# A change to a kernel

A Trainium2 kernel in raw Bass. Each change is traced through the code before it is run; then its result is given, and at the end why.

## The inputs

From the reference program:

~~~python
D_MODEL = 1024
BATCH = 1
SEQ = 512
DEPTH = 2
N_MIXERS = 3
D_FF = 2816
LN_EPS = 1e-5
ALPHA = (2 * DEPTH) ** 0.25
BETA = (8 * DEPTH) ** -0.25
GRID_W = 64
NA_HEADS = 16
NA_HEAD_DIM = D_MODEL // NA_HEADS
NA_ROWS = 8
NA_COLS = 16
NA_QB = 16
HGRN_HEAD_DIM = 128
HGRN_HEADS = D_MODEL // HGRN_HEAD_DIM
HGRN_CHUNK = 64
S5_GROUP_CH = 16
S5_STATE = 64
S5_GROUPS = D_MODEL // S5_GROUP_CH
S5_GROUP_BLOCK = 16
N_NA_LAYERS = (DEPTH + N_MIXERS - 1) // N_MIXERS
N_HGRN_LAYERS = (DEPTH + N_MIXERS - 2) // N_MIXERS
N_S5_LAYERS = (DEPTH + N_MIXERS - 3) // N_MIXERS
kernel_name = 'hybrid_na_hgrn2_s5_macaron_deepnorm_encoder'
_drawn_inputs = setup_inputs
def setup_inputs(seed: int = 0) -> dict:
    key = jax.random.key(seed)
    ks = jax.random.split(key, 24)
    d = D_MODEL
    def nrm(k, shape, s):
        return jax.random.normal(k, shape, jnp.float32) * s
    s5_shape = (N_S5_LAYERS, 2, S5_GROUPS, S5_STATE)
    n_idx = jnp.arange(S5_STATE, dtype=jnp.float32)
    return {
        'x': nrm(ks[0], (BATCH, SEQ, d), 1.0),
        'c': nrm(ks[1], (BATCH, d), 1.0),
        'ada_w': nrm(ks[2], (DEPTH, d, 9 * d), d ** -0.5),
        'ada_b': nrm(ks[3], (DEPTH, 9 * d), 0.01),
        'ln_g': 1.0 + nrm(ks[4], (DEPTH, 3, d), 0.01),
        'ln_b': nrm(ks[5], (DEPTH, 3, d), 0.01),
        'ffn_w_in': nrm(ks[6], (DEPTH, 2, d, 2 * D_FF), d ** -0.5),
        'ffn_w_out': nrm(ks[7], (DEPTH, 2, D_FF, d), BETA * D_FF ** -0.5),
        'na_w_qkv': nrm(ks[8], (N_NA_LAYERS, d, 3 * d), d ** -0.5),
        'na_rpb': nrm(ks[9], (N_NA_LAYERS, NA_HEADS, 2 * NA_ROWS - 1, 2 * NA_COLS - 1), 0.1),
        'na_w_out': nrm(ks[10], (N_NA_LAYERS, d, d), BETA * d ** -0.5),
        'hgrn_w_in': nrm(ks[11], (N_HGRN_LAYERS, d, 5 * d), d ** -0.5),
        'hgrn_lb_logits': nrm(ks[12], (2, DEPTH, d), 0.1),
        'hgrn_norm_g': 1.0 + nrm(ks[13], (N_HGRN_LAYERS, d), 0.01),
        'hgrn_w_out': nrm(ks[14], (N_HGRN_LAYERS, d, d), BETA * d ** -0.5),
        's5_a_re': -0.5 + nrm(ks[15], s5_shape, 0.01),
        's5_a_im': math.pi * n_idx + nrm(ks[16], s5_shape, 0.01),
        's5_log_dt': jax.random.uniform(ks[17], (N_S5_LAYERS, 2, S5_GROUPS), jnp.float32, math.log(1e-3), math.log(1e-1)),
        's5_b_re': nrm(ks[18], (N_S5_LAYERS, S5_GROUPS, S5_STATE, S5_GROUP_CH), (2 * S5_GROUP_CH) ** -0.5),
        's5_b_im': nrm(ks[19], (N_S5_LAYERS, S5_GROUPS, S5_STATE, S5_GROUP_CH), (2 * S5_GROUP_CH) ** -0.5),
        's5_c_re': nrm(ks[20], (N_S5_LAYERS, S5_GROUPS, S5_GROUP_CH, S5_STATE), S5_STATE ** -0.5),
        's5_c_im': nrm(ks[21], (N_S5_LAYERS, S5_GROUPS, S5_GROUP_CH, S5_STATE), S5_STATE ** -0.5),
        's5_d': nrm(ks[22], (N_S5_LAYERS, d), 1.0),
        's5_w_out': nrm(ks[23], (N_S5_LAYERS, d, 2 * d), BETA * d ** -0.5),
    }
def setup_inputs(seed=0):
    import zlib
    import numpy as np
    out = dict(_drawn_inputs(seed))
    spreads = {}
    factors = {'ada_b': 7.337, 'na_rpb': 8.0, 'hgrn_lb_logits': 8.0, 'hgrn_norm_g': 8.0}
    for name, (base, spread) in spreads.items():
        noise = np.random.default_rng([zlib.crc32(name.encode()), seed]).standard_normal(out[name].shape)
        drawn = base * np.exp(spread * noise) if base else spread * noise
        out[name] = jnp.asarray(drawn.astype(out[name].dtype))
    for name, factor in factors.items():
        out[name] = (out[name] * factor).astype(out[name].dtype)
    return out
~~~

## The kernel

This version passes the check below. Parts that the changes do not touch are left out, as marked.

~~~python
from contextlib import ExitStack
import concourse.bass as bass
from concourse import mybir
class Phase:
    def __init__(self, kind, iters, body, kt, ffn=None, layer=None, sub=None, half=None, tile0=0, mixer=None, last=False,
                 per_tile=1, ln=None):
        self.kind, self.iters, self.body, self.kt = kind, iters, body, kt
        self.ffn, self.layer, self.sub, self.half, self.tile0 = ffn, layer, sub, half, tile0
        self.mixer, self.last, self.per_tile, self.ln = mixer, last, per_tile, ln
        self.ada = None
class AdaRide:
    def __init__(self, n, ride0, layer, half0, start=0):
        self.n, self.ride0, self.layer, self.half0, self.start = n, ride0, layer, half0, start
P = 128
# ... lines 15 to 22 left out
T = 512
# ... lines 24 to 31 left out
GRID = 64
ROWS = T // GRID
NA_HEADS = 16
HD = D // NA_HEADS
QB = 16
CB = GRID // QB
KW = 32
KEYS = ROWS * KW
KEY_START = [0, 8, 24, 32]
# ... lines 41 to 49 left out
CH = 64
# ... lines 51 to 53 left out
PIPELINED = ("na", "hg")
# ... lines 55 to 72 left out
class Semaphores:
    def __init__(self, sem):
# ... lines 75 to 134 left out
        self.mean_rows = sem("mean_rows")
        self.fin_scaled = sem("fin_scaled")
        self.fin_ready = [sem(f"fin_ready{h}") for h in range(8)]
        self.out_done = sem("out_done")
        self.tab_zero = sem("tab_zero")
        self.tab_init = sem("tab_init")
        self.tab_in = sem("tab_in")
        self.bias_done = sem("bias_done")
        self.mask_done = sem("mask_done")
        self.q_ready = sem("q_ready")
        self.k_ready = sem("k_ready")
# ... lines 146 to 151 stand in the diff
        self.exp_done = sem("exp_done")
        self.inv_done = sem("inv_done")
        self.p_ready = sem("p_ready")
        self.pt_mm = sem("pt_mm")
        self.pt_ready0 = sem("pt_ready0")
        self.pt_ready1 = sem("pt_ready1")
        self.pv_mm = sem("pv_mm")
        self.o_copied = sem("o_copied")
        self.o_hi_done = sem("o_hi_done")
        self.o_ready = sem("o_ready")
        self.ev_done = sem("ev_done")
# ... lines 163 to 201 left out
def plan_phases():
# ... lines 203 to 205 left out
    for ffn in range(4):
        layer, sub = ffn // 2, ffn % 2
        for half, pairs in enumerate(HALF_PAIRS):
            add(kind="in", ffn=ffn, layer=layer, sub=sub, half=half, iters=pairs // 2, body=4, kt=KT, tile0=half * HALF_PAIRS[0])
            add(kind="out", ffn=ffn, layer=layer, sub=sub, half=half, iters=KT // 2, body=4, kt=pairs // 2, tile0=half * HALF_PAIRS[0],
                last=half == 1, per_tile=2, ln=[0, 2, 3, 5][ffn])
        if ffn == 0:
            add(kind="na", iters=NA_HEADS // 2, body=3, kt=KT)
            add(kind="out", ffn=None, mixer="na", iters=KT // 4, body=4, kt=KT, last=True, per_tile=1, ln=1)
        if ffn == 2:
            add(kind="hg", iters=HEADS, body=5, kt=KT)
            add(kind="out", ffn=None, mixer="hg", iters=KT // 4, body=4, kt=KT, last=True, per_tile=1, ln=4)
    half, ride = [4, 0], 0
    for m, (n, layer, start) in enumerate(((0, 0, 1), (1, 0, 0), (2, 0, 0), (6, 1, 1), (7, 1, 0), (8, 1, 0), (11, 1, 0))):
        phases[n].ada = AdaRide(m, ride - start, layer, half[layer] - start, start)
# ... lines 221 to 225 left out
    for n, ph in enumerate(phases):
        ph.n = n
        ph.u0, ph.p0, ph.y0, ph.t0 = unit, pair, otile, stat
        ph.uses, ph.last_user = list(uses), list(last_user)
        for s in range(ph.body):
            uses[s] += ph.iters
            last_user[s] = unit + (ph.iters - 1) * ph.body + s
        unit += ph.iters * ph.body
# ... lines 234 to 241 left out
def build(nc, x_in, c_in, ada_w, ada_b, ln_g, ln_b, ffn_w_in, ffn_w_out, na_w_qkv, na_rpb, na_w_out,
# ... lines 243 to 245 left out
    with ctx:
        def sb(name, shape, dt=F32, where=ctx):
            return where.enter_context(nc.sbuf_tensor(name, shape, dt))
# ... lines 249 to 262 left out
        ident = sb("ident", [P, P])
# ... lines 264 to 281 left out
        reg = ExitStack()
# ... lines 283 to 286 left out
        reg = ExitStack()
# ... lines 288 to 291 left out
            g32 = [sb(f"g32_{i}", [P, T], where=reg) for i in range(2)]
            ada_all = sb("ada_all", [P, KT, HM], where=reg)
            ada_raw = [ada_all[:, 2 * i:2 * i + 2, :] for i in range(4)]
            acc = sb("acc", [P, D], where=reg)
            acc_out = sb("acc_out", [P, D], where=reg)
            squares = sb("squares", [P, HM], where=reg)
            ride_sums = sb("ride_sums", [P, MAX_RIDES, HT, P // SQ], where=reg)
            pick = sb("pick", [P, SQ], where=reg)
            sb("ride_gap", [P, MAX_RIDES * P - HM - MAX_RIDES * HT * (P // SQ) - SQ], where=reg)
        reg = ExitStack()
        with reg:
            ona_hi = sb("ona_hi", [P, KT, T], F32R, where=reg)
# ... lines 304 to 310 stand in the diff
            p_sb = [sb(f"p_sb{i}", [P, CB, KEYS], where=reg) for i in range(2)]
            p_key = [sb(f"p_key{i}", [P, CB * 2, P], where=reg) for i in range(2)]
            mask = sb("mask", [P, 3, ROWS, KW], where=reg)
            gate = sb("gate", [P, 2], where=reg)
            p_max = [sb(f"p_max{i}", [P, CB], where=reg) for i in range(2)]
            p_neg = [sb(f"p_neg{i}", [P, CB], where=reg) for i in range(2)]
            p_sum = [sb(f"p_sum{i}", [P, CB], where=reg) for i in range(2)]
            p_inv = [sb(f"p_inv{i}", [P, CB], where=reg) for i in range(2)]
        reg = ExitStack()
        with reg:
            ohg_hi = sb("ohg_hi", [P, KT, T], F32R, where=reg)
            ohg_lo = sb("ohg_lo", [P, KT, T], F32R, where=reg)
# ... lines 323 to 347 left out
            on = h32[1]
            kk_tok = [zsum, qsum]
            qg = [sq, mean]
        xg = ada_all
        gain_in = [s_tmp[h][0:3, :] for h in range(2)]
        gain_hi = [h_lo[0:3, 4 + h, :] for h in range(2)]
        gain_off = [acc_out[0:3, h * HM:(h + 1) * HM] for h in range(2)]
        gain3 = [h_lo[0:3, h, :] for h in range(2)]
        mean_hi = h_lo[0:3, 2, :]
        mean3 = h_lo[0:3, 3, :]
        def last_shift(h):
            return g32[h % 2][:]
# ... lines 360 to 365 stand in the diff
        block = ctx.enter_context(nc.Block())
        win = ffn_w_in.rearrange("l s (k p) n -> l s p k n", p=P)
        wqkv = na_w_qkv.rearrange("l (k p) n -> l p k n", p=P)
        wna = na_w_out.rearrange("l (k p) n -> l p k n", p=P)
        whg = hgrn_w_in.rearrange("l (k p) (c n) -> l p k c n", p=P, n=D)
        whgo = hgrn_w_out.rearrange("l (k p) n -> l p k n", p=P)
        wout = ffn_w_out.rearrange("l s (k p) n -> l s p k n", p=P)
        ada = ada_w.rearrange("l (k p) n -> l k p n", p=P)
        def unit_of(ph, i, s):
            return ph.u0 + ph.body * i + s
        def source(ph, i, s):
            if ph.kind == "in":
                col = (ph.tile0 + s // 2) * P + (F if s % 2 else 0)
                return win[ph.layer, ph.sub, :, :, bass.ds(i * (2 * P) + col, P)]
            if ph.kind == "na":
                return wqkv[0, :, :, bass.ds(i * P + s * D, P)]
            if ph.kind == "hg":
                return whg[0, :, :, HG_COL[s], bass.ds(i * P if HG_COL[s] else i * 2 * HD, P)]
            if ph.ffn is None:
                w = wna if ph.mixer == "na" else whgo
                return w[0, :, :, bass.ds(i * (4 * P) + s * P, P)]
            k0 = ph.tile0 + (s % 2) * ph.kt
            return wout[ph.layer, ph.sub, :, k0:k0 + ph.kt, bass.ds(i * (2 * P) + (s // 2) * P, P)]
        def slot_free(eng, sem, ph, i, s):
            if isinstance(i, int) and i == 0:
                if ph.last_user[s] is not None:
                    eng.wait_ge(sem, ph.last_user[s] + 1)
            else:
                eng.wait_ge(sem, unit_of(ph, i, s) - ph.body + 1)
        def lot(ph, i, s):
            return i * 16 + 16 * (ph.uses[s] + 1)
        def drive(eng, convert, finish, end, after, ride=None, tail=None, gather=None):
            for n, ph in enumerate(phases):
                def steps(i):
                    for s in range(ph.body):
                        if ph.kind == "na" or s == 1 and ph.ada is not None and isinstance(i, int) and ph.ada.start == 1:
# ... lines 402 to 406 left out
                        if ride is not None and ph.ada is not None:
                            if s == 2:
                                gather(ph, i - 1)
                            if isinstance(i, int) and ph.ada.start == 1:
                                if s > 0:
                                    ride(ph, i, s - 1)
                                if s == ph.body - 1:
# ... lines 414 to 417 left out
                first = 1
                if ph.kind in PIPELINED:
                    steps(1)
                    steps(2)
                    first = 3
                if ph.ada is not None and ph.ada.start == 1:
                    steps(1)
                    first = 2
                if ph.mixer is not None:
                    steps(1)
                else:
                    with eng.Fori(first, ph.iters) as i:
                        steps(i)
                nxt = phases[n + 1] if n + 1 < len(phases) else None
                if tail is not None and ph.mixer is not None:
                    tail(ph, nxt)
                for s in range(0 if tail is not None and ph.mixer is not None else max(ph.body, 4)):
                    if nxt is not None and s < min(nxt.body, 4) and not (ph.last and s == 3):
                        convert(nxt, 0, s)
                    if s < ph.body:
                        finish(ph, ph.iters - 1, s)
                    if ride is not None and ph.ada is not None and s == 2:
                        gather(ph, ph.iters - 1)
                    if ride is not None and nxt is not None and nxt.ada is not None and nxt.ada.start == 0 and s < 4:
# ... lines 442 to 444 left out
                if nxt is not None and nxt.body == 5:
# ... lines 446 to 453 left out
        def _(sp):
            def load(ph, i, s):
                slot_free(sp, S.w_lo_done, ph, i, s)
                if ph.kind == "hg" and s == 4 and isinstance(i, int):
                    sp.wait_ge(S.unit_done, ph.u0)
                sp.dma_start(raw[s][:, 0:ph.kt, :], source(ph, i, s)).then_inc(S.w_loaded[s], 16)
            def ada_loads(ph, i, s):
                ride = i + ph.ada.ride0
                if not (isinstance(ride, int) and ride == 0):
                    if s == 3:
                        sp.wait_ge(S.acc_out_ready, ride + BOOT_Q)
                    else:
                        sp.wait_ge(S.ada_step, (ride - 1) * (KT - 1) + (BOOT_STEPS + 2 * s + 2))
                sp.dma_start(ada_raw[s], ada[ph.ada.layer, 2 * s:2 * s + 2, :, bass.ds((i + ph.ada.half0) * HM, HM)].rearrange("k p n -> p k n")
                             ).then_inc(S.ada_loaded[s], 16)
            def tab_loads(i):
                for hp in range(2):
                    if not isinstance(i, int):
                        sp.wait_ge(S.bias_done, i * 2 + hp - 1)
# ... lines 473 to 478 stand in the diff
                if q == 0:
                    b, dst = row, boot[row][:]
                else:
                    b = (q - 1) * 4 + row // 2
                    dst = boot[b][:, (row % 2) * HM:(row % 2 + 1) * HM]
                    if row == 0 and q == 1:
                        sp.wait_ge(S.ada_step, 4)
                    elif row == 0:
                        sp.wait_ge(S.acc_out_ready, 1)
                sp.dma_start(dst.rearrange("p (m c) -> p m c", m=2), src).then_inc(S.boot_loaded[b], 16)
            def x_load(h):
                c = slice(h * HM, (h + 1) * HM)
                sp.dma_start(x_tok[:, :, c], x_in[0, :, c].rearrange("(t p) d -> p t d", p=P)).then_inc(S.x_loaded[h], 16)
            sp.dma_start(vrow[40:48, 2, :], c_in.rearrange("b (r p) -> (b r) p", p=P)).then_inc(S.c_in, 16)
            sp.dma_start(vrow[0:8, 2, :], hgrn_norm_g.rearrange("l (r p) -> (l r) p", p=P)).then_inc(S.c_in, 16)
            sp.dma_start(vrow[8:40, 2, :], hgrn_lb_logits.rearrange("a l (r p) -> (a l r) p", p=P)).then_inc(S.c_in, 16)
# ... lines 495 to 497 left out
            sp.dma_start(vrow[0:72, 0, :], ada_b[0].rearrange("(r p) -> r p", p=P)).then_inc(S.small_in, 16)
            sp.dma_start(vrow[0:72, 1, :], ada_b[1].rearrange("(r p) -> r p", p=P)).then_inc(S.small_in, 16)
            sp.dma_start(vrow[72:120, 0, :], ln_g.rearrange("l s (r p) -> (l s r) p", p=P)).then_inc(S.small_in, 16)
            sp.dma_start(vrow[72:120, 1, :], ln_b.rearrange("l s (r p) -> (l s r) p", p=P)).then_inc(S.small_in, 16)
            for row in range(4, 8):
                boot_load(0, row)
            for s in range(4):
                load(phases[0], 0, s)
            x_load(1)
            for row in range(8):
                boot_load(1, row)
            for row in range(8):
                boot_load(2, row)
            sp.wait_ge(S.tab_zero, 1)
            sp.dma_start(table[:].rearrange("h r c -> (h r) c").rearrange("(a b) c -> a (b c)", b=2), zsum[:, 0:2 * TAB_C]).then_inc(S.tab_init, 16)
            sp.wait_ge(S.tab_init, 16)
            sp.dma_start(table[:, 0:RPB_R, 16:16 + RPB_C], na_rpb[0]).then_inc(S.tab_in, 16)
            for n, ph in enumerate(phases):
                if ph.kind == "na":
                    sp.wait_ge(S.tab_in, 16)
                    sp.wait_ge(S.unit_done, ph.u0)
                    tab_loads(0)
                if ph is phases[-1]:
                    sp.wait_ge(S.g_ready, phases[n - 1].p0 + 2 * phases[n - 1].iters)
                with sp.Fori(1, ph.iters) as i:
                    for s in range(ph.body):
                        load(ph, i, s)
                        if ph.ada is not None:
# ... lines 526 to 531 stand in the diff
                        load(nxt, 0, s)
                    if nxt is not None and nxt.ada is not None and nxt.ada.start == 0:
# ... lines 534 to 539 stand in the diff
                    sp.dma_start(dst, row.to_broadcast([3 if src is ln_g else P, HM])).then_inc(S.fin_in, 16)
            for h in (0, 2, 1, 3, 4, 5, 6, 7):
                sp.wait_ge(S.fin_ready[h], 1)
                sp.dma_start(out[0, (h // 2) * P:(h // 2 + 1) * P, (h % 2) * HM:(h % 2 + 1) * HM], out_half(h)).then_inc(S.out_done, 16)
            sp.wait_ge(S.out_done, 16 * 8)
        @block.scalar
        def _(act):
            def convert(ph, i, s):
                act.wait_ge(S.w_loaded[s], lot(ph, i, s))
                slot_free(act, S.unit_done, ph, i, s)
                nc.scalar.activation(w_hi[s][:, 0:ph.kt, :], raw[s][:, 0:ph.kt, :], ACT.Copy).then_inc(S.w_hi_done, 1)
            def finish(ph, i, s):
# ... lines 552 to 556 left out
                if ph.kind == "out" and ph.last and s % ph.per_tile == ph.per_tile - 1:
                    j = s // ph.per_tile
                    tile = i * (ph.body // ph.per_tile) + j
# ... lines 560 to 565 left out
                    else:
                        act.wait_ge(S.y_read, tile + ph.y0 + 3)
                        act.wait_ge(S.qsum_done, tile + ph.t0 + 2)
                        nc.scalar.activation(sq[:], x[:, bass.ds(tile, 1)], ACT.Square).then_inc(S.sq_done, 1)
                if ph.kind == "out" and ph.last and s == 2 and isinstance(i, int) and i == ph.iters - 1:
                    nc.scalar.activation(warm[:], one[:], ACT.Sqrt)
                    if ph.ln == NLN - 1:
                        act.wait_ge(S.fin_in, 16 * 4)
                        for h in range(2):
                            nc.scalar.activation(gain_hi[h], gain_in[h], ACT.Copy).then_inc(S.gain_high, 1)
                if ph.kind == "na":
                    if s == 0:
                        act.wait_ge(S.unit_done, unit_of(ph, i, s) + 1)
                        if not (isinstance(i, int) and i == 0):
                            act.wait_ge(S.s_mm, i * 2)
                        nc.scalar.activation(q_sb[:, ::-1, ::-1].rearrange("p c r -> p r c"), ps[:, 0, :].rearrange("p (r c) -> p r c", r=ROWS),
                                             ACT.Copy, scale=HD ** -0.5).then_inc(S.q_ready, 1)
                        if not (isinstance(i, int) and i == 0):
                            keys_turned(i - 1)
                    if s == 2:
# ... lines 586 to 596 stand in the diff
                        exponent(i, 1)
                if ph.kind == "hg":
                    hgrn_step(ph, i, s)
            def hgrn_step(ph, i, s):
                later = not (isinstance(i, int) and i == 0)
                bank = ps[:, HG_BANK[s], :]
                if s in (0, 1):
                    act.wait_ge(S.unit_done, unit_of(ph, i, s) + 1)
                    if later:
                        act.wait_ge(S.k1_done, i * 2 + s - 1)
                    nc.scalar.activation(f_sig[s][:], bank, ACT.Sigmoid).then_inc(S.ev_done, 1)
                    if later:
# ... lines 609 to 611 left out
                if s == 2:
# ... lines 613 to 616 left out
                    nc.scalar.activation(v_raw[:], bank, ACT.Copy).then_inc(S.ev_done, 1)
# ... lines 618 to 624 left out
                if s == 3:
# ... lines 626 to 629 left out
                    nc.scalar.activation(q_raw[:], bank, ACT.Copy)
# ... lines 631 to 634 left out
                    nc.scalar.activation(v_tok[:], ps[:, 3, :], ACT.Copy).then_inc(S.vtok_ready, 1)
# ... lines 636 to 645 left out
                if s == 4:
# ... lines 647 to 649 left out
                    nc.scalar.activation(gt_raw[:], bank, ACT.Copy)
# ... lines 651 to 654 left out
            def hgrn_keys(j, d):
                act.wait_ge(S.kkt_mm, j * 2 + d + 1)
                nc.scalar.activation(kk_tok[d][:], ps[:, 3, :], ACT.Copy).then_inc(S.kkt_ready, 1)
# ... lines 658 to 665 left out
                if not (isinstance(j, int) and j == 0):
                    act.wait_ge(S.n1_done, j)
                nc.scalar.activation(hstat[:, 1], hstat[:, 0], ACT.Ln, bias=eps_col[:], scale=1.0 / P).then_inc(S.lnv_done, 1)
                act.wait_ge(S.lnv_done, j + 1)
                nc.scalar.activation(hstat[:, 1], hstat[:, 1], ACT.Exp, scale=-0.5).then_inc(S.hrstd_done, 1)
            def exponent(j, hp):
                act.wait_ge(S.neg_done, j * 2 + hp + 1)
                for cb in range(CB):
                    ins = nc.scalar.activation(p_sb[hp][:, cb], p_sb[hp][:, cb], ACT.Exp,
                                               bias=p_neg[hp][:, cb:cb + 1], accum_out=p_sum[hp][:, cb:cb + 1])
                ins.then_inc(S.exp_done, 1)
# ... lines 677 to 684 stand in the diff
            def end(ph, i):
                if ph.kind == "na" and isinstance(i, int) and i == ph.iters - 1:
                    keys_turned(i)
                    second_turned(i)
                if ph.kind == "hg" and isinstance(i, int) and i == ph.iters - 1:
                    for d in range(2):
                        hgrn_keys(i, d)
                    square(i)
                    nc.scalar.preload_act_table_set("natural_log_exp_and_others")
                    root(i)
            def make_h(n):
# ... lines 696 to 714 left out
            def after(ph, nxt):
# ... lines 716 to 718 left out
                if nxt is not None and nxt.body > 3:
                    convert(nxt, 0, 3)
                if n == NLN - 1:
                    act.wait_ge(S.mean_row, 1)
                    nc.scalar.activation(mean_hi, ps[0:3, 4, :], ACT.Copy).then_inc(S.mean_high, 1)
                act.wait_ge(S.var_done, n + 1)
                nc.scalar.activation(tok[:, 2], tok[:, 2], ACT.Sqrt).then_inc(S.sd_done, 1)
                if n < NLN - 1:
                    act.wait_ge(S.mean_spread, n + 1)
                    act.wait_ge(S.cent_done, DVE_CENTRED * n + 1)
                    nc.scalar.activation(mean[:], ps[:, 6, :], ACT.Copy).then_inc(S.mean_copied, 1)
                    make_h(n + 1)
                else:
                    act.wait_ge(S.rstd_done, NLN)
                    for h in FIN_ACT:
                        act.wait_ge(S.fin_mm, FIN_TURNED[h])
                        nc.scalar.activation(out_half(h), ps[:, FIN_BANK[h], :], ACT.Copy,
                                             scale=tok[:, 3, h // 2:h // 2 + 1]).then_inc(S.fin_scaled, 1)
            def x_across(k):
                act.wait_ge(S.xt_mm, k + 1)
                nc.scalar.activation(x[:, k, :], ps[:, X_BANK[k % 3], :], ACT.Copy, scale=ALPHA).then_inc(S.xt_done, 1)
# ... lines 740 to 771 left out
        def _(dve):
# ... lines 773 to 781 left out
            def finish(ph, i, s):
                if ph.kind == "in" and s % 2 == 1:
# ... lines 784 to 788 left out
                    nc.vector.tensor_scalar(g_hi[:, bass.ds(i * 2 + par, 1)], g32[par][:], 1.0, None, ALU.mult).then_inc(S.g_hi_done, 1)
                    dve.wait_ge(S.g_hi_done, pair + 1)
                    nc.vector.tensor_tensor(g_lo[:, bass.ds(i * 2 + par, 1)], g32[par][:],
                                            g_hi[:, bass.ds(i * 2 + par, 1)].bitcast(F32), ALU.subtract).then_inc(S.g_ready, 1)
                if ph.kind == "out" and s % ph.per_tile == ph.per_tile - 1:
                    j = s // ph.per_tile
                    tile = i * (ph.body // ph.per_tile) + j
                    dve.wait_ge(S.unit_done, unit_of(ph, i, s) + 1)
                    m = M[:, ph.ln, :]
                    bank = MIX_OUT_BANK[i][s] if ph.mixer is not None else 4 + j % 2
                    xo = x[:, bass.ds(tile, 1)]
                    if not ph.last:
                        if ph.ln > 0:
                            dve.wait_ge(S.x_ready, KT * ph.ln)
                        nc.vector.scalar_tensor_tensor(out=xo, in0=ps[:, bank, :], scalar=m[:, bass.ds(tile, 1)], in1=xo,
                                                       op0=ALU.mult, op1=ALU.add).then_inc(S.y_read, 1)
                    else:
                        if ph.ffn is None:
# ... lines 807 to 813 left out
                        else:
                            nc.vector.scalar_tensor_tensor(out=xo, in0=ps[:, bank, :], scalar=m[:, bass.ds(tile, 1)],
                                                           in1=xo, op0=ALU.mult, op1=ALU.add).then_inc(S.y_read, 1)
                        if ph.ln == NLN - 1:
                            dve.wait_ge(S.y_read, tile + ph.y0 + 3)
                            nc.vector.tensor_scalar(xg[:, bass.ds(tile, 1)], xo, AG[:, NLN - 1, bass.ds(tile, 1)], None,
# ... lines 820 to 822 left out
                        if ph.mixer is None:
# ... lines 824 to 827 left out
                if ph.kind == "na":
# ... lines 829 to 843 left out
            def gain_split():
                for h in range(2):
                    dve.wait_ge(S.gain_high, h + 1)
                    nc.vector.tensor_scalar(gain_off[h], gain_hi[h].bitcast(F32), ident[0:3, 2:3], None, ALU.mult).then_inc(S.gain_sel, 1)
# ... lines 848 to 864 left out
            def add_bias(j, hp):
# ... lines 866 to 871 left out
                for cb in range(CB):
                    ins = nc.vector.tensor_tensor_reduce(
                        out=p_sb[hp][:, cb], in0=ps[:, SCORE_BANK[hp][cb // 2], (cb % 2) * KEYS:(cb % 2 + 1) * KEYS],
                        in1=bias[hp][:, VARIANT[cb]], scale=1.0, scalar=NEG, op0=ALU.add, op1=ALU.max,
                        accum_out=p_max[hp][:, cb:cb + 1])
# ... lines 877 to 879 left out
            def probabilities(j, hp):
# ... lines 881 to 884 left out
                for cb in range(CB):
                    ins = nc.vector.tensor_scalar(p_sb[hp][:, cb], p_sb[hp][:, cb], p_inv[hp][:, cb:cb + 1], None, ALU.mult)
                ins.then_inc(S.p_ready, 1)
            def attended(j):
                dve.wait_ge(S.pv_mm, j * 2 + 2)
                nc.vector.tensor_copy(zt[0][:].rearrange("p (r c) -> p c r", r=ROWS),
                                      ps[:, 7, ::-1].rearrange("p (c r) -> p c r", r=ROWS)).then_inc(S.o_copied, 1)
                dve.wait_ge(S.o_copied, j + 1)
                nc.vector.tensor_scalar(ona_hi[:, bass.ds(j, 1)], zt[0][:], 1.0, None, ALU.mult).then_inc(S.o_hi_done, 1)
                dve.wait_ge(S.o_hi_done, j + 1)
                nc.vector.tensor_tensor(ona_lo[:, bass.ds(j, 1)], zt[0][:], ona_hi[:, bass.ds(j, 1)].bitcast(F32),
# ... lines 896 to 905 left out
            def end(ph, i):
                if ph.kind == "na" and isinstance(i, int) and i == ph.iters - 1:
# ... lines 908 to 947 left out
            def forget(i, d):
                n = i * 2 + d
                dve.wait_ge(S.ev_done, i * 5 + d + 1)
                nc.vector.tensor_scalar(f_sig[d][:], f_sig[d][:], lb1[:, d, bass.ds(i, 1)], lb[:, d, bass.ds(i, 1)],
# ... lines 952 to 1009 left out
            def gated(j):
                dve.wait_ge(S.ot_mm, j + 1)
                dve.wait_ge(S.gs_done, j + 1)
                nc.vector.scalar_tensor_tensor(out=on[:], in0=ps[:, 7, :], scalar=vec[:, 2, bass.ds(j, 1)], in1=gt[:],
                                               op0=ALU.mult, op1=ALU.mult).then_inc(S.n2_done, 1)
                dve.wait_ge(S.n2_done, j + 1)
                nc.vector.tensor_scalar(ohg_hi[:, bass.ds(j, 1)], on[:], 1.0, None, ALU.mult).then_inc(S.hhi_done, 1)
                dve.wait_ge(S.hhi_done, j + 1)
                nc.vector.tensor_tensor(ohg_lo[:, bass.ds(j, 1)], on[:], ohg_hi[:, bass.ds(j, 1)].bitcast(F32),
                                        ALU.subtract).then_inc(S.ho_ready, 1)
            def ada_steps(slot, steps, k, w, row, last, arrived, free, width=HM):
# ... lines 1021 to 1031 left out
                if free is not None:
# ... lines 1033 to 1035 left out
            def ride_ada(ph, i, s):
                ride = i + ph.ada.ride0
# ... lines 1038 to 1049 left out
            def sum_ride(ph, i):
                if isinstance(i, int) and i < ph.ada.start:
                    return
                ride = i + ph.ada.ride0
# ... lines 1054 to 1058 left out
                nc.vector.tensor_reduce(ride_sums[:].rearrange("p i c m -> p i (c m)")[:, bass.ds(i - ph.ada.start, 1)],
                                        squares[:].rearrange("p (i n s) -> p i n s", i=1, s=SQ), AX.X, ALU.add).then_inc(S.ride_summed, 1)
            def take_mods(ph):
                n = ph.iters - ph.ada.start
                layer, h0 = ph.ada.layer, ph.ada.half0 + ph.ada.start
                c0, c1 = h0 * HT, (h0 + n) * HT
                dve.wait_ge(S.rides_picked, ph.ada.n + 1)
                nc.vector.tensor_tensor(mods[:, layer].rearrange("p a b -> p (a b)")[:, c0:c1], ps[:, ROW_BANK, 0:n * HT],
                                        vec[:, layer, c0:c1], ALU.add).then_inc(S.mods_taken, 1)
                dve.wait_ge(S.mods_taken, ph.ada.n + 1)
# ... lines 1069 to 1090 left out
            def after(ph, nxt):
                if ph.ada is not None:
# ... lines 1093 to 1127 left out
                if n == NLN - 1:
                    dve.wait_ge(S.mean_high, 1)
                    nc.vector.scalar_tensor_tensor(out=mean3, in0=mean_hi.bitcast(F32), scalar=ident[0:3, 1:2], in1=ps[0:3, 4, :],
# ... lines 1131 to 1153 left out
                if nxt is not None and nxt.body > 3:
# ... lines 1155 to 1173 left out
            nc.vector.tensor_reduce(pick[:], ident[:].rearrange("p (q r) -> p r q", r=SQ), AX.X, ALU.add).then_inc(S.pick_done, 1)
# ... lines 1175 to 1224 left out
        def _(pool):
            nc.gpsimd.memset(ident[:], 0.0).then_inc(S.hconst, 1)
            pool.wait_ge(S.hconst, 1)
            nc.gpsimd.affine_select(out=ident[:], in_=ident[:], compare_op=ALU.not_equal, fill=1.0, base=0,
# ... lines 1229 to 1251 left out
            def add_up(ph, i, j, tiles):
# ... lines 1253 to 1255 left out
                nc.gpsimd.tensor_tensor(zsum[:], zsum[:], x[:, bass.ds(tile, 1)], ALU.add).then_inc(S.zsum_done, 1)
# ... lines 1257 to 1261 left out
            def make_bias(i):
                for hp in range(2):
# ... lines 1264 to 1267 left out
                    for v in range(3):
                        ins = nc.gpsimd.tensor_tensor(bias[hp][:, v].rearrange("p (a b) -> p a b", b=KW),
                                                      tab[hp][:, :, SHIFT[v]:SHIFT[v] + KW], mask[:, v], ALU.add)
                    ins.then_inc(S.bias_done, 1)
            def make_mask():
                nc.gpsimd.memset(mask[:], 0.0).then_inc(S.mask_done, 1)
                tests = [(0, 0, KW, 8, -1, 71), (0, QB, KW, -8, 1, 56),
                         (1, 0, KW, 8, -1, 7), (1, 0, KW, -8, 1, 120),
                         (2, 0, QB, 8, -1, -57), (2, 0, KW, -8, 1, 184)]
                for n, (v, j0, j1, step, chan, base) in enumerate(tests):
                    pool.wait_ge(S.mask_done, n + 1)
                    part = mask[:, v, :, j0:j1]
                    nc.gpsimd.affine_select(out=part, in_=part, compare_op=ALU.is_ge, fill=NEG, base=base + step * j0 + (P - 1) * chan,
                                            pattern=[[0, ROWS], [step, j1 - j0]], channel_multiplier=-chan).then_inc(S.mask_done, 1)
                pool.wait_ge(S.mask_done, len(tests) + 1)
            def hgrn_constants():
# ... lines 1284 to 1287 left out
                for d in range(2):
                    first = (CH - 1) * d
                    nc.gpsimd.memset(keep[d][:].rearrange("p (c t) -> p c t", t=CH)[:, :, first:first + 1], 0.0).then_inc(S.hconst, 1)
# ... lines 1291 to 1337 left out
            first = True
            for ph in phases:
                if ph.kind == "na":
# ... lines 1341 to 1343 left out
                    with pool.Fori(1, ph.iters) as i:
                        make_bias(i)
                if ph.kind == "hg":
# ... lines 1347 to 1350 left out
                    with pool.Fori(2, ph.iters) as i:
                        gates(i)
                    both_ways(ph.iters - 1)
                if ph.kind == "out" and ph.last:
                    if first:
# ... lines 1356 to 1359 left out
                        first = False
                    else:
                        restart_sums(ph.ln)
                    tiles = ph.body // ph.per_tile
                    with pool.Fori(0, ph.iters - 1) as i:
# ... lines 1365 to 1374 left out
        def _(pe):
            def unit(ph, i, s, bank, hi, lo, first, start, stop, ready=None, at0=0, between=None):
                pe.wait_ge(S.w_lo_done, unit_of(ph, i, s) + 1)
                for k in range(ph.kt):
                    if ready is not None:
                        pe.wait_ge(ready[0], ready[1] + k + 1)
                    if between is not None and k == ph.kt - (2 if ph.mixer is None else 1):
# ... lines 1382 to 1387 left out
            def first_units(ph, banks, n, free=None):
                pe.wait_ge(S.h_half, n)
                for t0, t1 in ((0, TH), (TH, T)):
                    if t0 > 0:
                        pe.wait_ge(S.h_hi_done, n * KT + 1)
                    for s, bank in enumerate(banks[:3]):
                        if t0 == 0:
                            pe.wait_ge(S.w_lo_done, ph.u0 + s + 1)
                            if free is not None and s % 2 == 0:
# ... lines 1397 to 1399 left out
                for k in range(1, KT):
                    pe.wait_ge(S.h_hi_done, n * KT + k + 1)
                    for s, bank in enumerate(banks):
                        joins = 3 if s == 3 else 0
                        if k == joins:
                            pe.wait_ge(S.w_lo_done, ph.u0 + s + 1)
                            if free is not None and s % 2 == 0:
# ... lines 1407 to 1416 left out
            def out_part(ph, s, ks, bank_free=None):
                hi, lo, ready = (ona_hi, ona_lo, S.o_ready) if ph.mixer == "na" else (ohg_hi, ohg_lo, S.ho_ready)
# ... lines 1419 to 1429 left out
            def token_sums(bank, src, first, blocks=range(T // P)):
                for b in blocks:
                    ins = nc.tensor.matmul(ps[:, bank, b * P:(b + 1) * P], src[:, b * P:(b + 1) * P], mean_w[:], start=first and b == 0,
                                           stop=not first and b == T // P - 1, skip_group_check=True)
                return ins
            def spread(bank, row, blocks=range(T // P), at=0):
                for b in blocks:
                    ins = nc.tensor.matmul(ps[:, bank, (b - at) * P:(b - at + 1) * P], tok[:, row, b:b + 1].to_broadcast([P, P]), ident[:],
# ... lines 1438 to 1445 left out
            def keep_busy(ph, times):
                moving = ona_hi if ph.mixer == "na" else ohg_hi if ph.mixer == "hg" else g_hi
# ... lines 1448 to 1470 left out
            def turned(h):
                for k in range(HT):
                    kt = (h % 2) * HT + k
                    nc.tensor.matmul(ps[:, FIN_BANK[h], k * P:(k + 1) * P], xg[:, kt, (h // 2) * P:(h // 2 + 1) * P], ident[:],
# ... lines 1475 to 1506 left out
            def reduce_boot(q):
                k0, n = BOOT_K0[q], BOOT_K0[q + 1] - BOOT_K0[q]
                column = lambda k: (k // n) * KT + k0 + k % n
                if q > 0:
                    b = (q - 1) * 4 + 3
                    pe.wait_ge(S.boot_loaded[b], 48)
                    pe.wait_ge(S.norm_done, k0)
# ... lines 1514 to 1521 left out
            def x_turned(h):
                pe.wait_ge(S.x_loaded[h], 16)
                for k in range(h * HT, (h + 1) * HT):
                    if k >= 3:
                        pe.wait_ge(S.xt_done, k - 2)
                    for t in range(T // P):
                        ins = nc.tensor.transpose(ps[:, X_BANK[k % 3], t * P:(t + 1) * P], x_tok[:, t, k * P:(k + 1) * P], ident[:])
# ... lines 1529 to 1541 left out
            def boot_idle(times):
                for _ in range(times):
                    nc.tensor.matmul(ps[:, 2, 0:P], ident[:], ident[:], start=True, stop=True)
            def boot_busy(times):
                for _ in range(times):
                    nc.tensor.matmul(ps[:, 6, :], w_hi[0][:, 0, :], w_hi[0][:, 0:4, :], start=True, stop=True)
            def pick_rides(ph):
                n = ph.iters - ph.ada.start
                pe.wait_ge(S.pick_done, 1)
                pe.wait_ge(S.ride_summed, ph.ada.ride0 + ph.iters)
                if ph.ada.n > 0:
                    pe.wait_ge(S.mods_taken, ph.ada.n)
                for m in range(P // SQ):
                    ins = nc.tensor.matmul(ps[m * SQ:(m + 1) * SQ, ROW_BANK, 0:n * HT], pick[:],
                                           ride_sums[:, 0:n, :, m].rearrange("p i c -> p (i c)"), start=True, stop=True)
                ins.then_inc(S.rides_picked, 1)
            def keys(j):
# ... lines 1559 to 1567 stand in the diff
                    if not (isinstance(j, int) and j == 0):
                        values(j - 1)
                    keys(j)
                if part == 1:
                    turn(j, 0)
                if part == 2:
                    turn(j, 1)
            def scores(i):
                pe.wait_ge(S.q_ready, i + 1)
                pe.wait_ge(S.k_ready, i + 1)
                if isinstance(i, int) and i == 0:
                    pe.wait_ge(S.v_ready, 1)
# ... lines 1580 to 1584 left out
                for cb in range(CB):
                    k0 = KEY_START[cb]
                    for hp in range(2):
                        r = slice(64 * hp, 64 * hp + 64)
                        ins = nc.tensor.matmul(ps[:, SCORE_BANK[hp][cb // 2], (cb % 2) * KEYS:(cb % 2 + 1) * KEYS],
                                               q[r, (CB - 1 - cb) * P:(CB - cb) * P], k_sb[r, :, k0:k0 + KW], start=True, stop=True)
                ins.then_inc(S.s_mm, 2)
            def turn(i, hp):
                pe.wait_ge(S.p_ready, i * 2 + hp + 1)
                if hp == 0:
                    pe.wait_ge(S.vkey_ready, i + 1)
                else:
                    pe.wait_ge(S.pt_ready0, i + 1)
                for w in range(CB * 2):
                    ins = nc.tensor.transpose(ps[:, 5 + w // 4, (w % 4) * P:(w % 4 + 1) * P],
                                              p_sb[hp][:, w // 2, (w % 2) * P:(w % 2 + 1) * P], ident[:])
                ins.then_inc(S.pt_mm, 1)
            def values(i):
                if not (isinstance(i, int) and i == 0):
# ... lines 1604 to 1609 stand in the diff
                    cb = w // 2
                    for hp in range(2):
                        r = slice(64 * hp, 64 * hp + 64)
                        ins = nc.tensor.matmul(ps[r, 7, (CB - 1 - cb) * P:(CB - cb) * P], v_key[:, w, r], p_key[hp][:, w, :],
                                               start=w % 2 == 0, stop=w % 2 == 1)
                ins.then_inc(S.pv_mm, 2)
            def values_by_token(i):
                pe.wait_ge(S.ev_done, i * 5 + 3)
                if not (isinstance(i, int) and i == 0):
                    pe.wait_ge(S.kkt_ready, i * 2)
                for b in range(T // P):
                    ins = nc.tensor.transpose(ps[:, 3, b * P:(b + 1) * P], v_raw[:, b * P:(b + 1) * P], ident[:])
                ins.then_inc(S.vtok_mm, 1)
            def hgrn(j, part):
                first = isinstance(j, int) and j == 0
                if part in (0, 1):
# ... lines 1626 to 1634 left out
                    elif not first:
# ... lines 1636 to 1649 left out
                    for b in range(T // P):
                        c = slice(b * P, (b + 1) * P)
                        ins = nc.tensor.transpose(ps[:, 3, c], kk[d][:, c], ident[:])
                    ins.then_inc(S.kkt_mm, 1)
                if part in (1, 2):
# ... lines 1655 to 1658 left out
                    if d == 1 or not first:
# ... lines 1660 to 1666 left out
                if part == 3:
                    if not first:
# ... lines 1669 to 1684 left out
            def out_turned(j):
                pe.wait_ge(S.n1_done, j + 1)
                for b in range(T // P):
                    c = slice(b * P, (b + 1) * P)
                    ins = nc.tensor.transpose(ps[:, 7, c], on[:, c], ident[:])
# ... lines 1690 to 1692 left out
            nc.tensor.transpose(ps[:, 6, 2 * P:2 * P + 48], vrow[0:48, 2, :], ident[0:48, 0:48]).then_inc(S.vec_mm, 1)
            pe.wait_ge(S.silu_c, 1)
            pe.wait_ge(S.small_in, 16 * 4)
            for t in range(2):
                ins = nc.tensor.transpose(ps[:, 6, t * P:t * P + 120], vrow[0:120, t, :], ident[0:120, 0:120])
# ... lines 1698 to 1725 left out
            for ph in phases:
# ... lines 1727 to 1737 left out
                if ph.kind == "out":
                    hi, lo = (ona_hi, ona_lo) if ph.mixer == "na" else (ohg_hi, ohg_lo) if ph.mixer == "hg" else (g_hi, g_lo)
                    def units(i, between=None):
                        for s in range(4):
                            j = s // ph.per_tile
                            mid = between if s == 3 else None
                            if ph.mixer is not None:
# ... lines 1745 to 1753 left out
                if ph.kind in ("in", "out"):
                    peeled = ph.kind == "in" and ph.half == 0 or ph.ada is not None and ph.ada.start == 1
# ... lines 1756 to 1758 left out
                    if ph.mixer is None:
                        with pe.Fori(1 if peeled else 0, ph.iters - 1 if closing else ph.iters) as i:
                            units(i)
                    if ph.ada is not None:
# ... lines 1763 to 1766 left out
                if ph.kind == "na":
                    def proj(i, s):
                        if s == 0:
                            pe.wait_ge(S.q_ready, i)
                            pe.wait_ge(S.v_ready, i)
# ... lines 1772 to 1784 left out
                    with pe.Fori(2, ph.iters) as i:
                        pair(i)
                    last, nxt = ph.iters - 1, phases[ph.n + 1]
                    out_part(nxt, 0, range(0, 6), (S.v_ready, ph.iters))
# ... lines 1789 to 1799 left out
                if ph.kind == "hg":
# ... lines 1801 to 1823 left out
                    with pe.Fori(2, ph.iters) as i:
# ... lines 1825 to 1844 left out
def kernel(**inputs):
# ... lines 1846 to 1851 left out
    for name in _INS:
        a = _np.ascontiguousarray(inputs[name])
        arrays[f"in_{name}_dram"] = a
        args.append(nc.dram_tensor(f"in_{name}_dram", a.shape, _mybir.dt.from_np(a.dtype), kind="ExternalInput").ap())
    for i, (shape, dtype) in enumerate(_OUTS):
        dt = _mybir.dt.from_np(_np.dtype(dtype))
        args.append(nc.dram_tensor(f"out_{i}_dram", shape, dt, kind="ExternalOutput").ap())
# ... lines 1859 to 1862 left out
~~~

## The check

Each version is built for the chip and then run in the instruction-level simulator with its race detector on. The run must end, and the outputs must be finite and agree with the reference within bounds. A version can fail by a data race, a semaphore race, a deadlock, NaN or inf, wrong values, a read of memory that it has not written, or a refusal by the build. The simulator fills memory that was never written with NaN and refuses most reads of bytes that still belong to an earlier tile.

## Change 1, to the kernel above

~~~diff
--- before.py
+++ after.py
@@ -146,6 +146,8 @@
         self.v_ready = sem("v_ready")
         self.vkey_mm = sem("vkey_mm")
         self.vkey_ready = sem("vkey_ready")
+        self.v_stored = sem("v_stored")
+        self.vkey_in = sem("vkey_in")
         self.s_mm = sem("s_mm")
         self.bias_add = sem("bias_add")
         self.neg_done = sem("neg_done")
@@ -304,7 +306,8 @@
             ona_lo = sb("ona_lo", [P, KT, T], F32R, where=reg)
             q_sb = sb("q_sb", [P, GRID, ROWS], where=reg)
             k_sb = sb("k_sb", [P, ROWS, GRID], where=reg)
-            v_win = sb("v_win", [P, CB, ROWS, KW], where=reg)
+            v_dim = sb("v_dim", [P, T], where=reg)
+            v_row = sb("v_row", [P, T // P, P], where=reg)
             v_key = sb("v_key", [P, CB * 2, P], where=reg)
             tab = [sb(f"tab{i}", [P, ROWS, TAB_C], where=reg) for i in range(2)]
             bias = [sb(f"bias{i}", [P, 3, KEYS], where=reg) for i in range(2)]
@@ -360,6 +363,7 @@
         def out_half(h):
             return x_tok[:, h // 2, (h % 2) * HM:(h % 2 + 1) * HM]
         table = nc.dram_tensor("bias_rows", [NA_HEADS, RPB_R + 1, TAB_C], F32)
+        v_rows = nc.dram_tensor("v_rows", [T, P], F32)
         ps = ctx.enter_context(nc.psum_tensor("ps", [P, 8, 512], F32))
         flat = ps[:].rearrange("p b n -> p (b n)")
         S = Semaphores(lambda name: ctx.enter_context(nc.semaphore(name)))
@@ -473,6 +477,18 @@
                     sp.dma_start(tab[hp][:].rearrange("p a b -> p (a b)"),
                                  bass.AP(tensor=table, offset=i * (2 * (RPB_R + 1) * TAB_C) + hp * (RPB_R + 1) * TAB_C,
                                          ap=[[1, QB], [TAB_C, ROWS], [1, ROWS * TAB_C]])).then_inc(S.tab_loaded[hp], 16)
+            def v_windows(j):
+                sp.wait_ge(S.vkey_ready, j + 1)
+                if not (isinstance(j, int) and j == 0):
+                    sp.wait_ge(S.vkey_in, j * (16 * CB * 2))
+                sp.dma_start(v_rows[:].rearrange("(b p) d -> p b d", p=P), v_row[:]).then_inc(S.v_stored, 16)
+                sp.wait_ge(S.v_stored, j * 16 + 16)
+                if not (isinstance(j, int) and j == 0):
+                    sp.wait_ge(S.pv_mm, j * 2)
+                for w in range(CB * 2):
+                    first = (w % 2) * (ROWS // 2) * GRID + KEY_START[w // 2]
+                    sp.dma_start(v_key[:, w], bass.AP(tensor=v_rows, offset=first * P,
+                                                      ap=[[GRID * P, ROWS // 2], [P, KW], [1, P]])).then_inc(S.vkey_in, 16)
             def boot_load(q, row):
                 k0, k1 = BOOT_K0[q], BOOT_K0[q + 1]
                 src = ada[0, row, :, 0:2 * D].rearrange("p (m c) -> p m c", m=2)[:, :, k0 * P:k1 * P]
@@ -526,6 +542,7 @@
                             ada_loads(ph, i, s)
                     if ph.kind == "na":
                         tab_loads(i)
+                        v_windows(i - 1)
                 nxt = phases[n + 1] if n + 1 < len(phases) else None
                 for s in range(4):
                     if nxt is not None and s < nxt.body:
@@ -534,6 +551,8 @@
                         ada_loads(nxt, 0, s)
                 if nxt is not None and nxt.body == 5:
                     load(nxt, 0, 4)
+                if ph.kind == "na":
+                    v_windows(ph.iters - 1)
             for h in range(2):
                 for dst, src in ((gain_in[h], ln_g), (last_shift(h), ln_b)):
                     row = src[LAYERS - 1, 2:3, h * HM:(h + 1) * HM]
@@ -586,11 +605,7 @@
                         act.wait_ge(S.unit_done, unit_of(ph, i, s) + 1)
                         if not (isinstance(i, int) and i == 0):
                             act.wait_ge(S.vkey_mm, i)
-                        v = ps[:, 2 if isinstance(i, int) and i == 0 else 0, :].rearrange("p (r c) -> p r c", r=ROWS)
-                        for cb in range(CB):
-                            k0 = KEY_START[cb]
-                            ins = nc.scalar.activation(v_win[:, cb], v[:, :, k0:k0 + KW], ACT.Copy)
-                        ins.then_inc(S.v_ready, 1)
+                        nc.scalar.activation(v_dim[:], ps[:, 2 if isinstance(i, int) and i == 0 else 0, :], ACT.Copy).then_inc(S.v_ready, 1)
                         if not (isinstance(i, int) and i == 0):
                             second_turned(i - 1)
                         exponent(i, 0)
@@ -677,8 +692,8 @@
             def keys_turned(j):
                 act.wait_ge(S.vkey_mm, j + 1)
                 if not (isinstance(j, int) and j == 0):
-                    act.wait_ge(S.pv_mm, j * 2)
-                nc.scalar.activation(v_key[:], ps[:, 5:7, :], ACT.Copy).then_inc(S.vkey_ready, 1)
+                    act.wait_ge(S.v_stored, j * 16)
+                nc.scalar.activation(v_row[:], ps[:, 5, :], ACT.Copy).then_inc(S.vkey_ready, 1)
             def second_turned(j):
                 act.wait_ge(S.pt_mm, j * 2 + 2)
                 nc.scalar.activation(p_key[1][:], ps[:, 5:7, :], ACT.Copy).then_inc(S.pt_ready1, 1)
@@ -1559,9 +1574,8 @@
                 pe.wait_ge(S.v_ready, j + 1)
                 if not (isinstance(j, int) and j == 0):
                     pe.wait_ge(S.pt_ready1, j)
-                for w in range(CB * 2):
-                    src = v_win[:, w // 2].rearrange("p a b -> p (a b)")[:, (w % 2) * P:(w % 2 + 1) * P]
-                    ins = nc.tensor.transpose(ps[:, 5 + w // 4, (w % 4) * P:(w % 4 + 1) * P], src, ident[:])
+                for b in range(T // P):
+                    ins = nc.tensor.transpose(ps[:, 5, b * P:(b + 1) * P], v_dim[:, b * P:(b + 1) * P], ident[:])
                 ins.then_inc(S.vkey_mm, 1)
             def attend(j, part):
                 if part == 0:
@@ -1604,6 +1618,7 @@
                     pe.wait_ge(S.o_copied, i)
                 pe.wait_ge(S.pt_ready0, i + 1)
                 pe.wait_ge(S.pt_ready1, i + 1)
+                pe.wait_ge(S.vkey_in, i * (16 * CB * 2) + 16 * CB * 2)
                 if not (isinstance(i, int) and i == NA_HEADS // 2 - 1):
                     pe.wait_ge(S.bias_add, i * 2 + 4)
                 for w in range(CB * 2):
~~~

### Trace

1. The hunks in order.
   - Semaphores `v_stored` and `vkey_in` are added.
   - SBUF `v_win` [P,4,8,32] is replaced by `v_dim` [P,512] and `v_row` [P,4,128].
   - DRAM scratch `v_rows` [512,128] is added.
   - SP gains `v_windows(j)`: one store of `v_row`, then eight loads into `v_key`.
   - The SP loop of phase "na" calls `v_windows(i - 1)` at the end of each trip.
   - After the loads of the next phase, SP calls `v_windows(ph.iters - 1)`.
   - ACT evacuates V with one copy into `v_dim`.
   - `keys_turned` now copies bank 5 into `v_row`, waiting on `v_stored` instead of `pv_mm`.
   - `keys` on PE makes four transposes into bank 5 instead of eight into banks 5 and 6.
   - `values` gains a wait on `vkey_in`.

2. Space and shapes. `v_win` took 4·8·32·4 = 4096 bytes per partition; `v_dim` and `v_row` take 2048 + 2048, so there is no growth. ACT copies 512 elements from bank 5 into `v_row`, four blocks of 128. Both are fp32, and ACT may read PSUM and write SBUF. The DMAs touch SBUF and DRAM only. This closes.

3. Do the gathered keys keep the old order? Before, chunk w took rows 0–3 or 4–7 of the window, with 32 columns from `KEY_START[w // 2]`, so key = (row mod 4)·32 + column. Now transpose b puts token 128b+p on partition p, and the store's `"(b p) d -> p b d"` writes row 128b+p. For w = 0 the load starts at token 0 and steps 64 tokens over 4 rows, with 32 tokens each. For w = 5, `first` = 256 + 24 = 280. For w = 7, `first` = 256 + 32 = 288, and the last token is 288 + 192 + 31 = 511, in bounds. The 4·32 = 128 source rows fill 128 partitions, the way `tab_loads` splits 16·8. The order is kept.

4. Are the DMA counts sound? Each `v_windows(j)` adds 16 to `v_stored` and 8·16 = 128 to `vkey_in`. PE waits `i * (16 * CB * 2) + 16 * CB * 2`: 128 for i = 0, 512 for i = 3, 1024 for i = 7. The Trainium skill's DMA page warns that DMAs sharing one semaphore can fill each other's counts. Here the wait asks for the whole sum of a batch, and the next batch starts only after `sp.wait_ge(S.vkey_in, j * (16 * CB * 2))`. The same page says a DMA reading what another wrote must wait for the full completion count; `sp.wait_ge(S.v_stored, j * 16 + 16)` does so for `v_rows`.

5. Can buffers be overwritten early? `v_dim`: the ACT copy for i waits `vkey_mm` ≥ i, so the transposes of i-1 are done. `v_row`: `keys_turned(j)` waits `v_stored` ≥ 16j, so stores 0 to j-1 have landed. `v_key`: the loads for j wait `pv_mm` ≥ 2j, and `values` adds 2 per pair, so pair j-1 has been used. `v_rows`: its store waits for the earlier loads. Bank 5: `turn(j, 0)` waits `vkey_ready` ≥ j+1, and `keys(j)` waits `pt_ready1` ≥ j. All are ordered.

6. SP now blocks inside its loop: can that hold back loads which its own wait needs? `ph.iters` = 16 // 2 = 8, so the trips are i = 1 to 7. Trip 1 loads weights of pair 1, then `v_windows(0)` waits `vkey_ready` ≥ 1. That comes from `keys_turned(0)`, which ACT calls only in `finish(ph, 1, 0)` (`keys_turned(i - 1)`). In `steps(2)` that call stands near `convert(ph, 2, 0)`, whose load belongs to trip 2. Which of the two comes first for "na" stands in the omitted lines after `if ph.kind == "na" or s == 1 ...`, so the middle trips are undecided from the printed lines. If `finish` is first, trips 1 to 6 flow: `finish(ph, i, 0)` needs only weights loaded in trip i before the wait.

7. The last trip needs no hidden line. In trip 7 SP loads weights of pair 7, runs `tab_loads(7)`, then `v_windows(6)`, which begins `sp.wait_ge(S.vkey_ready, 7)`. Increments of `vkey_ready` come only from `keys_turned`, one per call. It is called in `finish(ph, i, 0)` for i ≥ 1, and in `end` for the last pair. The seventh increment is `keys_turned(6)`, inside `finish(ph, 7, 0)`.

8. When does ACT reach `finish(ph, 7, 0)`? `steps(i)` serves `finish` of i-1, as `gather(ph, i - 1)` and the closing `finish(ph, ph.iters - 1, s)` show, so the loop ending at `steps(7)` finishes pair 6 and leaves `vkey_ready` at 6. The closing loop of `drive` follows. The na phase has `mixer` None, `last` False and a next phase of body 4. At s = 0 the printed order is `convert(nxt, 0, s)`, then `finish(ph, ph.iters - 1, s)`.

9. `convert(nxt, 0, 0)` begins `act.wait_ge(S.w_loaded[s], lot(ph, i, s))`, with value 16·(uses[0] + 1), where uses[0] counts every earlier load of slot 0, the eight of na included. It therefore needs the new load. SP issues that as `load(nxt, 0, s)` after its Fori, behind `v_windows(6)`.

10. Does anything break the circle? SP waits for `vkey_ready` = 7, which needs ACT past `convert(nxt, 0, 0)`; ACT waits for `w_loaded[0]`, which needs SP past `v_windows(6)`. Both are in-order streams, and no other engine increments either semaphore in the printed code. In the old code SP had no such wait and ran on to `load(nxt, 0, s)`. The author placed `v_windows(7)` after the next phase's loads, but `v_windows(6)` stands before them. The circle is closed on every schedule.

11. Weighing: layout, counts and buffer reuse hold. The SP/ACT circle at the end of the attention phase is certain, and an earlier one is possible if the omitted order is convert first. Either stops the run in the same way, before any output is stored. The forecast is a deadlock: SP at `vkey_ready` ≥ 7 and ACT at the first weight load of the attention output phase.

Verdict before the run: it deadlocks (chance of passing: 4 in 100).

### Result

The version deadlocked.

~~~text
DeadlockException: Deadlock detected!
simulate(): machine quiescent with 15 timeline(s) still parked — deadlock:
  Core 0: ACT waits for SP, SP waits for ACT.
  The program has branches, so an instruction said to be still to come may never run.
  Core 0: ACT is stuck at I-1951 (EventSemaphore, just before kernel.py:569): w_loaded0 (Sem233) is 432 and must be >= 448. SP I-439 (DMA
~~~

## Trying a fix

Steps 7 to 10 found this circle. The message's ACT wait matches step 9: slot 0 had 19 uses before "na" and 8 in it, so `convert(nxt, 0, 0)` needs 16·28 = 448; 432 is those 27 loads. The SP half of the message is cut.

~~~diff
--- before.py
+++ after.py
@@ -473,5 +473,5 @@
             def tab_loads(i):
                 for hp in range(2):
-                    if not isinstance(i, int):
+                    if not (isinstance(i, int) and i == 0):
                         sp.wait_ge(S.bias_done, i * 2 + hp - 1)
                     sp.dma_start(tab[hp][:].rearrange("p a b -> p (a b)"),
@@ -536,5 +536,5 @@
                 if ph is phases[-1]:
                     sp.wait_ge(S.g_ready, phases[n - 1].p0 + 2 * phases[n - 1].iters)
-                with sp.Fori(1, ph.iters) as i:
+                with sp.Fori(1, ph.iters - 1 if ph.kind == "na" else ph.iters) as i:
                     for s in range(ph.body):
                         load(ph, i, s)
@@ -544,4 +544,8 @@
                         tab_loads(i)
                         v_windows(i - 1)
+                if ph.kind == "na":
+                    for s in range(ph.body):
+                        load(ph, ph.iters - 1, s)
+                    tab_loads(ph.iters - 1)
                 nxt = phases[n + 1] if n + 1 < len(phases) else None
                 for s in range(4):
@@ -553,4 +557,5 @@
                     load(nxt, 0, 4)
                 if ph.kind == "na":
+                    v_windows(ph.iters - 2)
                     v_windows(ph.iters - 1)
             for h in range(2):
~~~

SP now issues the next phase's first loads before `v_windows(6)`, so ACT can pass 448 and reach `keys_turned(6)`. The peeled pair 7 keeps its `bias_done` waits, 13 and 14, through the new guard; space and DMA totals stay unchanged. The remaining risk is the never-reached tail: `v_windows(7)` still precedes the output phase's second loads, and the order in which PE and ACT drain pair 7 rests partly on left-out lines. A pass is likely. Chance of passing: 85 in 100.

The patched version passed the check.

The run confirms that the circle is gone and that the tail up to the output stores completes; it was not run on a chip. The patch cures the fault and keeps the whole change. It gives up issuing `v_windows(6)` ahead of the next phase's four first loads. By the printed order a call right after `load(nxt, 0, 0)` should also open the circle, since only that load feeds the convert before `finish(ph, 7, 0)`; the order in which PE and DVE drain pair 7 is partly left out. The new guard in `tab_loads` was not tested alone.

## Why change 1 failed

The deciding rule comes from the code: in an in-order stream, a wait must not stand ahead of a load that the awaited engine needs first. Before the change, SP's waits in that loop named `w_lo_done` and `bias_done`, not `vkey_ready`. The Trainium skill's page on hangs lists unsatisfiable semaphore waits as a cause, so the unpatched version would hang on a chip too (not run).

The trace in hindsight. The forecast was right, and steps 7 to 10 decided it. Step 6 left the middle trips open because the order of `convert` and `finish` there is left out. The failing run settles that: the slot-0 load of trip 7 had landed, so SP had got through trips 1 to 6. The patched version keeps the layout, the DMA counts and the buffer waits of steps 2 to 5, and its pass supports them: `first` of 280 and 288, last token 511, `vkey_in` waits of 128, 512 and 1024.

To carry over. When a wait on another engine's progress is added to an in-order queue that also issues loads, check at every trip, the last one and the phase change included, whether that engine must first consume a load queued behind the wait.
